# A change to a kernel

A Trainium2 kernel in raw Bass. Each change is traced through the code before it is run; then its result is given, and at the end why.

## The inputs

From the reference program:

~~~python
D_MODEL = 1024
BATCH = 1
SEQ = 512
DEPTH = 1
D_PLE = 256
HEAD_DIM = 64
ROPE_DIM = HEAD_DIM // 4
ROPE_THETA = 500000.0
N_HEADS_A = 8
N_HEADS_B = 8
WIDTH_A = N_HEADS_A * HEAD_DIM
WIDTH_B = N_HEADS_B * HEAD_DIM
N_IDX_HEADS = 8
IDX_DIM = 64
TOPK_MAX = 256
Q_BLOCK = 128
EPS = 1e-6
NEG = -1e30
SPLITS = (WIDTH_A, HEAD_DIM, HEAD_DIM, WIDTH_A,
          N_IDX_HEADS * IDX_DIM, IDX_DIM, N_IDX_HEADS,
          WIDTH_B, WIDTH_B, WIDTH_B, N_HEADS_B, WIDTH_B)
D_IN = sum(SPLITS)
DEPTH_2 = 2
GRID_W = 64
CTX_LEN = 256
D_MIX = D_MODEL
BRANCH_W = D_MIX // 2
A_HEADS = 8
A_QK = BRANCH_W // (2 * A_HEADS)
A_V = 2 * A_QK
CONV_W = 3
C_HEADS = 8
C_HEAD_DIM = BRANCH_W // C_HEADS
NA_KH = 8
NA_KW = 16
D_GROUPS = 8
D_GROUP_W = BRANCH_W // D_GROUPS
ROPE_BASE = 10000.0
N_EVEN = (DEPTH_2 + 1) // 2
N_ODD = DEPTH_2 // 2
EVEN_IN = 8 * BRANCH_W
ODD_IN = 6 * BRANCH_W
_drawn_inputs = setup_inputs
def setup_inputs(seed=0):
    out = dict(first_inputs(seed))
    for name, value in second_inputs(seed + 1).items():
        if name != "x":
            out[name + "_2"] = value
    return out
def setup_inputs(seed=0):
    import zlib
    import numpy as np
    out = dict(_drawn_inputs(seed))
    spreads = {}
    factors = {'g_post': 13.034,
     'g_ple': 17.108,
     'lam_a_2': 64.0,
     'subln_a_2': 34.301,
     'rpb_c_2': 38.17,
     'b_mod_2': 7.485,
     'norm_pre_2': 2.787,
     'norm_post_2': 3.896}
    for name, (base, spread) in spreads.items():
        noise = np.random.default_rng([zlib.crc32(name.encode()), seed]).standard_normal(out[name].shape)
        drawn = base * np.exp(spread * noise) if base else spread * noise
        out[name] = __import__('jax').numpy.asarray(drawn.astype(out[name].dtype))
    for name, factor in factors.items():
        out[name] = (out[name] * factor).astype(out[name].dtype)
    return out
~~~

## The kernel

This version passes the check below. Parts that the changes do not touch are left out, as marked.

~~~python
from contextlib import ExitStack
import numpy as np
import concourse.bass as bass
from concourse import mybir
F32 = mybir.dt.float32
F32R = mybir.dt.float32r
ALU = mybir.AluOpType
ACT = mybir.ActivationFunctionType
AX = mybir.AxisListType
P = 128
S = 512
L = 256
D = 1024
NK = D // P
ST = S // P
LT = L // P
HEADS = 8
TOPK = S // 4
EPS = 1e-6
NEG = -1e30
# ... lines 21 to 35 left out
GUEST = {host: mod for host, mod in zip(HOSTS, MODS)}
# ... lines 37 to 46 left out
COL = {}
# ... lines 48 to 57 left out
    ident = np.eye(P)
# ... lines 59 to 90 left out
def lay_out(a):
# ... lines 92 to 143 left out
    bias = np.full((HEADS, 2, 64, 14, 64), NEG, f)
# ... lines 145 to 158 left out
class Attention:
    def __init__(self, tiles, keys, maps, wide):
        self.tiles, self.keys, self.maps, self.wide = tiles, keys, maps, wide
        self.duos = [(pair, t) for pair in range(HEADS // 2) for t in range(tiles)]
        self.steps = 2 * len(self.duos)
    def tile(self, i):
        return self.duos[i // 2][1]
    def next_preps(self, i):
        pair, at = divmod(i, 2 * self.tiles)
        at -= 2 * self.tiles - 2 if self.maps == 2 else 2
        return (pair + 1, at) if at in (0, 1) and pair + 1 < HEADS // 2 else None
def build(nc, dram, out):
    with ExitStack() as ctx:
        def sb(name, shape, dt=F32):
            return ctx.enter_context(nc.sbuf_tensor(name, shape, dt))
        def sem(name):
            return ctx.enter_context(nc.semaphore(name))
        XH, XL = (sb(n, [P, NK, S], F32R) for n in ("x_high", "x_low"))
        CH, CL = (sb(n, [P, NK, L], F32R) for n in ("ctx_high", "ctx_low"))
        BH, BL = (sb(n, [P, 4, S], F32R) for n in ("b_high", "b_low"))
        KH, KL = (sb(n, [P, 4, S + L], F32R) for n in ("k_high", "k_low"))
        QM = sb("q_masked", [P, 4, 2, S], F32R)
        CT = sb("decay", [HEADS, 2, S], F32R)
        MASKR = sb("mask_r", [P, 2, P], F32R)
        WH, WL = (sb(n, [P, ROOM, 512], F32R) for n in ("w_high", "w_low"))
        RAW = sb("w_raw", [P, 2, 4, 512])
        MX = sb("mod_x", [P, NK, 4], F32R)
        SQC = sb("squares_sb", [P, len(SQ), P])
        TAB = sb("tables_sb", [P, 2, S])
        COLS = sb("cols_sb", [P, N_COLS])
        SEL = sb("sel_sb", [4, 2 + 2 * P])
        SM = sb("small", [P, 96])
        MC = sb("mod_cols", [P, 2, 16, 2])
        MROW, GROW = (sb(n, [4, 2, 512]) for n in ("mod_rows", "gate_rows"))
        LAM = sb("lam_sb", [P, 4 * 32])
        AR_COLS = 12352
        AR = sb("arena", [P, AR_COLS])
        CHA, CLA = (t[:, :, :].rearrange("p (a two) n -> p a (two n)", two=2) for t in (CH, CL))
        def arena(at, *shape):
            n = int(np.prod(shape))
            assert at + n <= AR_COLS, (at, shape)
            v = AR[:, at:at + n]
            if len(shape) == 2:
                v = v.rearrange("p (a b) -> p a b", a=shape[0])
            if len(shape) == 3:
                v = v.rearrange("p (a b c) -> p a b c", a=shape[0], b=shape[1])
            return v
        PS = ctx.enter_context(nc.psum_tensor("psum", [P, 8 * 512], F32))
        BANK = [PS[:, 512 * b:512 * b + 512] for b in range(8)]
        square = lambda name: SQC[:, SQ[name], :]
        col = lambda name, k=0: COLS[:, COL[name][0] + k:COL[name][0] + k + 1]
        ident = square("ident")
# ... lines 211 to 215 left out
        def sig(name):
            if name not in named:
                named[name] = sem(name)
            return named[name]
        def tile_in(t):
            return sig(f"x_in{t}" if t < ST else f"ctx_in{t - ST}")
        before, begun = {}, {}
        def stage(kind, name, n):
            if (kind, name) not in begun:
                begun[kind, name] = before.get(kind, 0)
# ... lines 226 to 231 stand in the diff
            eng.wait_ge(bank_full[b], n + 1)
            return BANK[b]
        def consumed(eng, key):
            b, n = fills[key]
            eng.wait_ge(bank_free[b], n + 1)
        def frees(ins, key):
            ins.then_inc(bank_free[fills[key][0]], 1)
# ... lines 239 to 273 left out
        A_X = arena(0, ST, D)
# ... lines 275 to 280 left out
        A_WI = arena(7712, 4, 8)
        A_QI = arena(7744, 4, S)
        A_SCW = arena(7744, 3, S)
        A_SC = arena(9792, 3, S)
        A_R = arena(11328, 2, S)
        A_KF = arena(3328, 2, S)
# ... lines 287 to 297 left out
        M_O = arena(0, ST, D)
        M_X = arena(4096, ST, D)
        M_PIN = arena(8192, ST, 256)
# ... lines 301 to 309 stand in the diff
        E_QCP = arena(2048, 2, S)
        E_V = arena(3072, LT + ST, 512)
        E_KF = arena(6144, 4, S)
        E_R = arena(8192, 2, S)
        E_P = arena(6144, 4, S + L)
        E_PT = arena(9216, 4, S + L)
# ... lines 316 to 321 left out
        pair = lambda t: t.rearrange("p (a n) -> p a n", a=2)
        E_ROW = arena(3072, 2, D)
        E_BROW, E_NROW = arena(9216, D), arena(10240, D)
        E_O = arena(6144, ST + LT, D)
        E_X = arena(0, 3, D)
# ... lines 327 to 336 left out
        N_ROW = arena(2048, D)
        N_BROW, N_NROW = arena(4096, D), arena(5120, D)
        N_O = arena(8192, ST, D)
        N_X = arena(3072, 3, D)
        gate_row = lambda layer, i: (MROW if layer else GROW)[:, i % 2, :]
        PAIR_BIAS = lambda h: N_B[:, h % 2, :]
# ... lines 343 to 345 left out
        def _(pe):
# ... lines 347 to 360 left out
            def next_bank(key):
                turn[0] += 1
                return open_bank(key, (turn[0] - 1) % 8)
            def fills_bank(mm, key):
                mm.then_inc(bank_full[fills[key][0]], 1)
            used, tied = [0], {}
            by_k = lambda hi, lo, n: [(hi[:, k, :], lo[:, k, :]) for k in range(n)]
            X, C, B, CA, MXS = (by_k(*p) for p in ((XH, XL, NK), (CH, CL, NK), (BH, BL, 4), (CHA, CLA, 4), (MX, MX, NK)))
            split = lambda name: lambda k: pe.wait_ge(sig(name), k + 1)
            turned = lambda name: lambda k: consumed(pe, (name, k))
            due = []
            def unit(chunk, k, x, c=None):
# ... lines 373 to 377 left out
                for i, (kind, j, a, b) in enumerate(spec):
                    key = (chunk, i)
                    acc = next_bank(key) if k == 0 else BANK[fills[key][0]]
                    hi, lo = (c if kind.endswith("c") else x)[k]
# ... lines 382 to 398 left out
                    for n, (l, r) in enumerate(passes):
                        mm = pe.matmul(o, l, r, start=(k == 0 and n == 0 and kind != "fc"),
# ... lines 401 to 403 left out
                if k < len(units) - 1:
                    used[0] += 1
                    mm.then_inc(w_used, 1)
# ... lines 407 to 410 left out
            def turn_due():
                while due:
                    layer, i = due.pop()
                    consumed(pe, (f"mod{layer}_{i}", 0))
                    acc = next_bank(("modT", layer, i))
                    for j in range(4):
                        mm = pe.matmul(acc[:, 2 * j:2 * j + 2], MROW[:, i % 2, P * j:P * j + P], SEL[:, 0:2],
                                       start=True, stop=True)
                    fills_bank(mm, ("modT", layer, i))
            def gemm(chunk, x, c=None, ready=None):
                n = len(UNITS[chunk])
                for k in range(n):
                    if ready:
                        ready(k)
                    unit(chunk, k, x, c)
                    if chunk in GUEST:
                        unit("mod%d_%d" % GUEST[chunk], k, MXS)
                    if k == min(3, n - 2):
                        turn_due()
                if chunk in GUEST and GUEST[chunk][1] < 4:
                    due.append(GUEST[chunk])
            def turns(name, tiles, src, n_k):
                for k in range(n_k):
                    acc = next_bank((name, k))
# ... lines 435 to 440 stand in the diff
                    acc = next_bank((name, i))
                    fills_bank(pe.matmul(acc[:, :], square(perm), q, start=True, stop=True), (name, i))
            def scores(key, bank, prep, t, kh, kl, extra=()):
                pe.wait_ge(sig("qm"), prep + 1)
                qh, ql = (QM[:, slot_of(prep), n, P * t:P * t + P] for n in range(2))
                n_keys = kh.shape[-1]
                acc = (open_bank if n_keys <= 512 else open_two)(key, bank)
                for c0 in range(0, n_keys, 512):
                    part = slice(c0, min(c0 + 512, n_keys))
                    passes = [(qh, kh[:, part], c0), (ql, kh[:, part], c0), (qh, kl[:, part], c0), *extra]
                    for n, (l, r, c) in enumerate(passes):
                        mm = pe.matmul(acc[:, c:c + r.shape[-1]], l, r, start=n == 0, stop=n == len(passes) - 1)
                fills_bank(mm, key)
                qm_last[prep] = key
            def attention(name, keys_of, v_of, p_of, pt_of, extra=lambda head, t, w: ()):
# ... lines 456 to 462 left out
                def turn(i):
# ... lines 464 to 467 left out
                    for c in range(0, n, 4):
                        key = (name, "T", i, c)
                        acc = open_bank(key, 4 + (i % 2 if a.wide <= 512 else c // 4))
                        for kt in range(c, min(n, c + 4)):
                            mm = pe.transpose(acc[:, P * (kt - c):P * (kt - c) + P],
                                              p_of(i)[:, P * kt:P * kt + P], ident)
                        fills_bank(mm, key)
                def values(i):
# ... lines 476 to 486 left out
                    acc = BANK[fills[key][0]]
                    for kt in range(*((0, middle) if half == 0 else (middle, n))):
                        for hh in range(2):
                            mm = pe.matmul(acc[64 * hh:64 * hh + 64, 0:P], v_of(2 * pr + hh, kt),
# ... lines 491 to 507 left out
                        values(i)
                        score(i + lead, 1)
                turn(a.steps - 1)
                for i in range(a.steps, a.steps + 3):
                    values(i)
            pe.wait_ge(sig("consts_in"), 16 * 5)
            pe.wait_ge(sig("xn"), ST)
            turns("xT", ST, A_X, NK)
            gemm("keys", X, ready=turned("xT"))
            gemm("qi", X)
            gemm("qa", X)
            rotate("rope_a", ROPE_A, "perm_a")
            pe.wait_ge(sig("ki_split"), 1)
            for h in range(HEADS):
                for t in range(1, ST):
# ... lines 523 to 537 left out
            def decay(head, t, w):
                one = MASKR[0:HEADS, 0, head:head + 1].broadcast_to((HEADS, P))
# ... lines 540 to 546 left out
            gemm("ma1", X)
            gemm("ba0", CA, ready=split("oa_lo"))
            gemm("ba1", CA)
            gemm("mb0", X)
            gemm("mb1", X)
            gemm("bb0", B, ready=split("ob_lo"))
            gemm("bb1", B)
            gemm("wo0", X, ready=split("mrg_lo"))
            gemm("wo1", X)
            pe.wait_ge(sig("p_in"), 16)
            turns("pT", ST, M_PIN, 2)
            gemm("ple0", B, ready=turned("pT"))
            gemm("ple1", B)
# ... lines 560 to 565 stand in the diff
                for i in (4, 5):
                    consumed(pe, (f"mod{layer}_{i}", 0))
                    for v in range(2 - layer):
                        key = ("modG", layer, i, v)
# ... lines 570 to 580 stand in the diff
            gemm("e_v", X, C)
            pe.wait_ge(sig("ke_lo"), 4)
            for j in range(2):
                consumed(pe, ("e_k", 4 + j))
            for i in range(ST + LT):
# ... lines 586 to 591 left out
            for i in range(6):
                pe.wait_ge(sig("sq"), i + 1)
                acc = next_bank(("ms", i))
                fills_bank(pe.matmul(acc[:, :], square("ones_blk"), E_SQ[:, i, :], start=True, stop=True),
                           ("ms", i))
            for chunk in ("e_ga", "cb", "ub", "bb", "gc"):
                gemm(chunk, X, C)
            gate_rows(0)
            mixed = [(BH[:, k, :], BL[:, k, :]) for k in range(4)] + X[4:]
# ... lines 601 to 612 stand in the diff
                consumed(pe, ("n_k", i))
            for i in range(ST + LT):
                consumed(pe, ("n_v", i))
            attention("n", keys, lambda head, kt: N_V[:, kt, 64 * head:64 * head + 64],
                      lambda i: N_P[:, i % 3, :], lambda d, hh, kt: N_PT[:, 2 * (d % 2) + hh, P * kt:P * kt + P])
            for chunk in ("gn", "ud", "gd"):
                gemm(chunk, X)
            gemm("dft0", B, ready=turned("ud"))
            gemm("dft1", B)
            for j in range(4):
                for i in range(2):
                    consumed(pe, (f"dft{i}", j))
                acc = next_bank(("fmix", j))
# ... lines 626 to 642 left out
        def _(sp):
# ... lines 644 to 646 left out
            sp.dma_start(COLS[:, :], dram["cols"]).then_inc(sig("consts_in"), 16)
            sp.dma_start(TAB[:, :, :], dram["tables"][0:2].rearrange("a p n -> p a n")).then_inc(sig("consts_in"), 16)
            sp.dma_start(SEL[:, :], dram["sel"]).then_inc(sig("consts_in"), 16)
            sp.dma_start(LAM[:, :], dram["lam"].broadcast_to((P, P))).then_inc(sig("consts_in"), 16)
            for g in range(N_GRANULES):
# ... lines 652 to 654 left out
                sp.dma_start(RAW[:, g % 2, :, :].rearrange("p a n -> p (a n)"),
                             dram["stream"][g]).then_inc(raw_in[g % 2], 16)
        SSQ, NEGMAX, ROWSUM, RINV, TOP8 = 0, 16, 24, 32, 40
        scr = lambda c, n=1: SM[:, c:c + n]
        @block.scalar
        def _(act):
            at = [0]
            def high(upto):
                while at[0] <= min(upto, N_UNITS - 1):
# ... lines 664 to 668 left out
                    act.copy(WH[:, u % ROOM, :], RAW[:, (u // 4) % 2, u % 4, :]).then_inc(w_hi, 1)
                    at[0] += 1
            def ahead(chunk):
                high(UNITS[chunk][-1] + ROOM - 1)
            def link(ins):
                n = act_step[0] = act_step[0] + 1
# ... lines 675 to 687 stand in the diff
                   .then_inc(root_made, 1)
            def guest_rows(host):
                layer, i = GUEST[host]
                key = (f"mod{layer}_{i}", 0)
                ps = filled(act, key)
                if (layer, i) in ((0, 4), (0, 5)):
# ... lines 694 to 701 left out
            def prep(name, head, m, q, mask, width=S):
# ... lines 703 to 705 left out
                act.activation(QM[:, slot_of(p), 0, 0:width], q, ACT.Copy, scale=mask).then_inc(sig("qm_hi"), 1)
# ... lines 707 to 711 left out
            for n in range(2):
                act.copy(MASKR[:, n, :], SQC[:, n, :]).then_inc(sig("mask_r"), 1)
# ... lines 714 to 836 left out
            for half, name in enumerate(("ma", "mb")):
# ... lines 838 to 844 left out
                for c in range(2):
                    ahead(f"{('ba', 'bb')[half]}{c}")
                    if half:
                        for j in range(4 * c, 4 * c + 4):
                            act.wait_ge(sig("mrg"), j + 1)
                            act.copy(XH[:, j, :], M_MG[:, 8 + j, :]).then_inc(sig("mrg_hi"), 1)
            act.wait_ge(sig("mrg_lo"), 8)
            for t in range(ST):
                act.dma_start(M_X[:, t, :], dram["x"][P * t:P * t + P, :]).then_inc(sig(f"x_in{t}"), 16)
            act.dma_start(M_PIN[:, :, :], dram["p"].rearrange("(t p) n -> p t n", p=P)).then_inc(sig("p_in"), 16)
            for r, v in enumerate((M_GPOST, M_GPLE)):
                act.dma_start(v, dram["rows"][r:r + 1, :].broadcast_to((P, D))).then_inc(sig("norm_rows_in"), 16)
# ... lines 857 to 865 left out
                consumed(act, ("wo1", t))
            rms("o", ST, lambda t: M_O[:, t, :], o_ready, M_JUNK)
            for k in range(2):
# ... lines 869 to 874 stand in the diff
                    ps = filled(act, (f"ple{c}", t))
                    frees(act.copy(M_O[:, t, 512 * c:512 * c + 512], ps[:, :]), (f"ple{c}", t))
# ... lines 877 to 883 stand in the diff
                    ps = filled(act, (f"pg{c}", t))
                    if i >= 2:
                        act.wait_ge(sig("ge"), i - 1)
# ... lines 887 to 906 stand in the diff
                ps = filled(act, ("e_q", i))
                q = E_QT[:, i, :] if i < 4 else E_QCP[:, i - 4, :]
                frees(act.activation(q, ps[:, :], ACT.Copy, scale=32 ** -0.5), ("e_q", i))
            ahead("e_k")
            for i in range(6):
# ... lines 912 to 914 left out
                else:
                    p = 2 * (i - 4)
                    act.copy(KH[:, p:p + 2, 0:L], pair(ps)).then_inc(sig("kc_hi"), 1)
# ... lines 918 to 921 left out
            for j in range(4):
                act.wait_ge(sig("rope_e_out"), 5 + j)
                act.copy(KH[:, j, L:L + S], E_KF[:, j, :]).then_inc(sig("ke_hi"), 1)
            def exps_two(name):
                def f(i, t, m):
# ... lines 927 to 931 left out
                    frees(act.activation(E_P[:, 2 * (i % 2) + m, 0:w], PS[:, 512 * b:512 * b + w], ACT.Exp,
                                         bias=scr(NEGMAX + c), accum_out=scr(ROWSUM + c)), key)
# ... lines 934 to 975 left out
            act.dma_start(E_BROW, dram["rows"][4:5, :].broadcast_to((P, D))).then_inc(sig("gate_rows0_in"), 16)
            act.dma_start(E_NROW, dram["rows"][2:3, :].broadcast_to((P, D))).then_inc(sig("gate_rows0_in"), 16)
            act.wait_ge(sig("x2_out"), 16 * ST)
            for t in range(3):
                src = dram["x2"][P * t:P * t + P, :]
                act.dma_start(E_X[:, t, :], src).then_inc(tile_in(t), 16)
            act.wait_ge(sig("row0"), 4)
            ahead("eo0")
            for c in range(2):
                if c:
                    ahead("eo1")
                for t in range(ST + LT - 2 * c):
                    ps = filled(act, (f"eo{c}", t))
                    frees(act.copy(E_O[:, t, 512 * c:512 * c + 512], ps[:, :]), (f"eo{c}", t))
            def e_ready(t):
                consumed(act, ("eo0", t))
                consumed(act, ("eo1", t))
            rms("eo", ST + LT, lambda t: E_O[:, t, :], e_ready, M_JUNK, c=0)
            for t in range(3, ST + LT):
# ... lines 995 to 1014 stand in the diff
                p = 2 * (i - 4)
                hi, k = (KH[:, i, 0:S], ps) if i < 4 else (KH[:, p:p + 2, S:S + L], pair(ps))
                act.copy(hi, k).then_inc(sig("nk_hi"), 1)
# ... lines 1018 to 1021 left out
            def exps_n(i, t, m):
# ... lines 1023 to 1030 left out
                if t == ST - 1 and i // (2 * ST) + 1 < HEADS // 2:
                    h = 2 * (i // (2 * ST)) + hh
                    act.dma_start(PAIR_BIAS(h), dram["bias"][h + 2]).then_inc(sig(f"bias_in{hh}"), 16)
# ... lines 1034 to 1039 left out
            for j in range(4):
                act.wait_ge(sig("gn_g"), j + 1)
                act.copy(KH[:, j, 0:S], N_QT[:, j, :]).then_inc(sig("nix_hi"), 1)
# ... lines 1043 to 1056 left out
            for j in range(4):
                consumed(act, ("fmix", j))
                act.copy(XH[:, 4 + j, :], N_Y[:, j, :]).then_inc(sig("nix_hi"), 1)
            act.wait_ge(sig("nix_lo"), 8)
            act.dma_start(N_BROW, dram["rows"][5:6, :].broadcast_to((P, D))).then_inc(sig("gate_rows1_in"), 16)
            act.dma_start(N_NROW, dram["rows"][3:4, :].broadcast_to((P, D))).then_inc(sig("gate_rows1_in"), 16)
            act.wait_ge(sig("row1"), 2)
            for t in range(3):
                act.dma_start(N_X[:, t, :], dram["x3"][P * t:P * t + P, :]).then_inc(sig(f"x_in{t}"), 16)
            act.dma_start(N_QT[:, 0:2, :].rearrange("p a n -> p (a n)"), dram["x3"][P * 3:P * 4, :]).then_inc(sig("x_in3"), 16)
# ... lines 1067 to 1075 left out
            for t in range(ST):
                act.wait_ge(sig("x4"), t + 1)
                act.dma_start(out[P * t:P * t + P, :], N_O[:, t, :]).then_inc(sig("stored"), 16)
            act.wait_ge(sig("stored"), 16 * ST)
        @block.vector
        def _(dve):
            dve_step = [0]
            def link(ins):
# ... lines 1084 to 1093 stand in the diff
                qm = QM[:, slot_of(p), :, 0:width]
                dve.scalar_tensor_tensor(qm[:, 1, :], q, mask, qm[:, 0, :].bitcast(F32), ALU.mult,
                                         ALU.subtract).then_inc(sig("qm"), 1)
            def low(out, x, hi, hi_name, n):
                dve.wait_ge(sig(hi_name), n)
                return dve.tensor_tensor(out, x, hi.bitcast(F32), ALU.subtract)
            rms("x", ST)
            for t in range(ST):
                dve.wait_ge(sig(f"x_in{t}"), 16)
                dve.tensor_scalar(A_X[:, t, :], A_X[:, t, :], scr(SSQ + t), None, ALU.mult).then_inc(sig("xn"), 1)
# ... lines 1104 to 1134 left out
            for i, (q, src) in enumerate(ROPE_A):
# ... lines 1136 to 1139 left out
                if i == 1:
                    for n in range(2):
                        dve.wait_ge(sig("rope_a_out"), n + 1)
                        ins = low(BL[:, n, :], A_KF[:, n, :], BH[:, n, :], "ki_hi", n + 1)
# ... lines 1144 to 1151 left out
            for h in range(HEADS):
                if h + 1 < HEADS:
                    prep_i(h + 1)
                for t in range(1, ST):
                    i, w = 3 * h + t - 1, P * (t + 1)
                    consumed(dve, ("i", i))
                    r, acc = A_R[:, i % 2, 0:w], A_SC[:, t - 1, 0:w]
                    if h == 0:
                        ins = dve.tensor_scalar(acc, r, A_WI[:, t, h:h + 1], None, ALU.mult)
                    else:
                        dve.wait_ge(sig("idx_sum"), i - 2)
                        ins = dve.scalar_tensor_tensor(acc, r, A_WI[:, t, h:h + 1], acc, ALU.mult, ALU.add)
                    ins.then_inc(sig("idx_sum"), 1)
            def topk(t):
# ... lines 1166 to 1168 left out
                src = sc
                for _ in range(TOPK // 8):
                    link(dve.max(best, src))
                    link(dve.match_replace(work, best, src, TAKEN))
                    src = work
# ... lines 1174 to 1277 left out
            for c, name, q, hi, lo in (("ga", "oa", A_QA, CHA, CLA), ("gb", "ob", A_QB, BH, BL)):
# ... lines 1279 to 1285 left out
                for j in range(4):
                    dve.wait_ge(sig(f"{name}_g"), j + 1)
                    low(lo[:, j, :], q[:, j, :], hi[:, j, :], f"{name}_hi", j + 1).then_inc(sig(f"{name}_lo"), 1)
            modulation(0, (0, 1, 2))
            for half, name in enumerate(("ba", "bb")):
                for j in range(8):
# ... lines 1292 to 1298 left out
                    if half:
                        consumed(dve, key)
                        dve.tensor_tensor(g, g, M_MG[:, j, :], ALU.add).then_inc(sig("mrg"), 1)
                        dve.wait_ge(sig("mrg"), j + 1)
                        low(XL[:, j, :], g, XH[:, j, :], "mrg_hi", j + 1).then_inc(sig("mrg_lo"), 1)
            modulation(1, (0,))
# ... lines 1305 to 1318 stand in the diff
            modulation(1, (1,))
# ... lines 1320 to 1327 stand in the diff
                    consumed(dve, (f"pg{c}", t))
# ... lines 1329 to 1361 stand in the diff
                frees(low(KL[:, p, 0:L], pair(ps), KH[:, p, 0:L], "kc_hi", i + 1), ("e_k", 4 + i))
            dve.wait_ge(sig("tab_e_in"), 16)
            for i, (q, src) in enumerate(ROPE_E):
                consumed(dve, src)
# ... lines 1366 to 1368 left out
            for j in range(4):
                dve.wait_ge(sig("rope_e_out"), 5 + j)
                low(KL[:, j, L:L + S], E_KF[:, j, :], KH[:, j, L:L + S], "ke_hi", j + 1).then_inc(sig("ke_lo"), 1)
# ... lines 1372 to 1449 left out
            low_mixed([(XH[:, 4 + j, :], XL[:, 4 + j, :], E_Y[:, j, :]) for j in range(4)],
                      [(CH[:, 4 + 2 * p:6 + 2 * p, :], CL[:, 4 + 2 * p:6 + 2 * p, :], pair(E_YCP[:, p, :])) for p in range(2)], 6)
            dve.wait_ge(sig("mix_lo"), 12)
            dve.wait_ge(sig("gate_rows0_in"), 32)
            modulation(0, (4, 5), (lambda v: E_ROW[:, v, :], E_BROW, E_NROW))
# ... lines 1455 to 1478 stand in the diff
                part = (slice(None), i, slice(0, S)) if i < 4 else (slice(None), p, slice(S, S + L))
                frees(low(KL[part], ps if i < 4 else pair(ps), KH[part], "nk_hi", i + 1), ("n_k", i))
            for t in range(LT):
                ps = filled(dve, ("n_v", ST + t))
                frees(dve.tensor_copy(N_V[:, ST + t, :], ps[:, :]), ("n_v", ST + t))
            def max_n(i, t, m):
# ... lines 1485 to 1491 left out
                bias = PAIR_BIAS(hh)[:, 64 * (6 - 2 * t):64 * (14 - 2 * t)]
# ... lines 1493 to 1508 left out
            for j in range(4):
                low(KL[:, j, 0:S], N_QT[:, j, :], KH[:, j, 0:S], "nix_hi", j + 1).then_inc(sig("nix_lo"), 1)
# ... lines 1511 to 1521 left out
            for j in range(4):
                consumed(dve, ("fmix", j))
                low(XL[:, 4 + j, :], N_Y[:, j, :], XH[:, 4 + j, :], "nix_hi", 5 + j).then_inc(sig("nix_lo"), 1)
            dve.wait_ge(sig("gate_rows1_in"), 32)
            modulation(1, (4, 5), (lambda v: N_ROW, N_BROW, N_NROW))
# ... lines 1527 to 1540 stand in the diff
    from concourse.bass_utils import run_bass_kernel_spmd
    nc = bacc.Bacc("TRN2", target_bir_lowering=False, num_devices=1)
    arrays = lay_out(inputs)
    dram = {n: nc.dram_tensor(n, arrays[n].shape, F32, kind="ExternalInput").ap() for n in INPUTS}
    for n in ("x2", "x3"):
        dram[n] = nc.dram_tensor(n + "_kept", (S, D), F32, kind="Internal").ap()
# ... lines 1547 to 1550 left out
~~~

## The check

Each version is built for the chip and then run in the instruction-level simulator with its race detector on. The run must end, and the outputs must be finite and agree with the reference within bounds. A version can fail by a data race, a semaphore race, a deadlock, NaN or inf, wrong values, a read of memory that it has not written, or a refusal by the build. The simulator fills memory that was never written with NaN and refuses most reads of bytes that still belong to an earlier tile.

## Change 1, to the kernel above

~~~diff
--- before.py
+++ after.py
@@ -226,6 +226,7 @@
                 before[kind] = begun[kind, name] + n
             return sig(kind), begun[kind, name]
         fills, count, turn = {}, [0] * 8, [0]
+        globals()["FILLS"] = fills
         unit_done = {}
         def filled(eng, key):
             b, n = fills[key]
@@ -301,9 +302,10 @@
         M_TMP = arena(8192, 2, S)
         M_GPOST = arena(9216 + 1024, D)
         M_GPLE = arena(10240 + 1024, D)
-        M_JUNK = TAB[:, :, :].rearrange("p a n -> p (a n)")
+        M_JUNK = QM[:, 0, :, :].rearrange("p a n -> p (a n)")
+        G_TC = TAB[:, :, :]
         G_XN = arena(0, ST, D)
-        G_CX = arena(10240, LT, D)
+        G_CX = arena(9216, LT, D)
         G_T = arena(8192, 4, S)
         E_QT = arena(0, 4, S)
         E_QC = arena(2048, 4, L)
@@ -435,6 +437,14 @@
                     for t in range(tiles):
                         mm = pe.transpose(acc[:, P * t:P * t + P], src[:, t, P * k:P * k + P], ident)
                     fills_bank(mm, (name, k))
+            def turn_pairs(name, src):
+                for p in range(NK // 2):
+                    acc = next_bank((name, p))
+                    for k in range(2):
+                        for t in range(LT):
+                            c = L * k + P * t
+                            mm = pe.transpose(acc[:, c:c + P], src[:, t, P * (2 * p + k):P * (2 * p + k) + P], ident)
+                    fills_bank(mm, (name, p))
             def rotate(name, tiles, perm):
                 for i, (q, src) in enumerate(tiles):
                     consumed(pe, src)
@@ -560,6 +570,8 @@
             pe.wait_ge(sig("x1"), ST)
             turns("x1T", ST, M_X, NK)
             gemm("pg0", X, ready=turned("x1T"))
+            pe.wait_ge(sig("cn"), LT)
+            turn_pairs("cT", G_CX)
             gemm("pg1", X)
             turn_due()
             def gate_rows(layer):
@@ -570,11 +582,9 @@
                         acc = next_bank(key)
                         fills_bank(pe.matmul(acc[:, :], SEL[:, 2 + P * v:2 + P * v + P], gate_row(layer, i),
                                              start=True, stop=True), key)
-            pe.wait_ge(sig("cn"), LT)
-            turns("cT", LT, G_CX, NK)
             pe.wait_ge(sig("x2n"), ST)
             turns("x2T", ST, G_XN, NK)
-            pe.wait_ge(sig("cT_lo"), NK)
+            pe.wait_ge(sig("cT_lo"), NK // 2)
             gemm("e_q", X, C, ready=split("x2T_lo"))
             gemm("e_k", X, C)
             rotate("rope_e", ROPE_E, "perm_e")
@@ -601,12 +611,12 @@
             mixed_c = [(KH[:, k, 0:L], KL[:, k, 0:L]) for k in range(4)] + C[4:]
             gemm("eo0", mixed, mixed_c, ready=lambda k: pe.wait_ge(sig("mix_lo"), 3 * (k // 2) + 3))
             gemm("eo1", mixed, mixed_c)
-            pe.wait_ge(sig("c3n"), LT)
-            turns("c3T", LT, E_O[:, ST:, :], NK)
             pe.wait_ge(sig("x3n"), ST)
             turns("x3T", ST, G_XN, NK)
-            pe.wait_ge(sig("c3T_lo"), NK)
             gemm("n_q", X, ready=split("x3T_lo"))
+            pe.wait_ge(sig("c3n"), LT)
+            turn_pairs("c3T", E_O[:, ST:, :])
+            pe.wait_ge(sig("c3T_lo"), NK // 2)
             gemm("n_k", X, C)
             gemm("n_v", X, C)
             for i in range(6):
@@ -675,13 +685,20 @@
                 ins.then_inc(sig("act_step"), 1)
                 act.wait_ge(sig("act_step"), n)
             act_step = [0]
-            def rms(name, n, src, ready, junk, c=SSQ, width=D):
+            def rms(name, n, src, ready, junk, c=SSQ, width=D, each=False):
                 squares_summed, b = stage("squares_summed", name, n)
                 for t in range(n):
                     ready(t)
                     if b + t:
                         act.wait_ge(squares_summed, b + t)
                     act.activation(junk, src(t), ACT.Square, accum_out=scr(c + t)).then_inc(squares_summed, 1)
+                    if each:
+                        root_made, r = stage("root_made", name, n)
+                        act.wait_ge(squares_summed, b + t + 1)
+                        act.activation(scr(c + t), scr(c + t), ACT.Sqrt, bias=col("eps"), scale=1.0 / width)\
+                           .then_inc(root_made, 1)
+                if each:
+                    return
                 act.wait_ge(squares_summed, b + n)
                 root_made, b = stage("root_made", name, 1)
                 act.activation(scr(c, n), scr(c, n), ACT.Sqrt, bias=col("eps"), scale=1.0 / width)\
@@ -869,6 +886,8 @@
                 ps = filled(act, ("pT", k))
                 act.copy(BH[:, k, :], ps[:, :]).then_inc(sig("pT_hi"), 1)
             act.wait_ge(sig("x1"), ST)
+            for t in range(LT):
+                act.dma_start(G_CX[:, t, :], dram["ctx"][P * t:P * t + P, :]).then_inc(sig(f"ctx_in{t}"), 16)
             for c in range(2):
                 ahead(f"ple{c}")
                 for t in range(ST):
@@ -877,7 +896,14 @@
             for k in range(NK):
                 ps = filled(act, ("x1T", k))
                 act.copy(XH[:, k, :], ps[:, :]).then_inc(sig("x1T_hi"), 1)
+            rms("cx", LT, lambda t: G_CX[:, t, :], lambda t: act.wait_ge(sig(f"ctx_in{t}"), 16), M_JUNK, c=8)
+            def affine_pairs(name):
+                for p in range(NK // 2):
+                    consumed(act, (name, p))
+                    act.copy(CH[:, 2 * p:2 * p + 2, :], pair(G_TC[:, p % 2, :])).then_inc(sig(f"{name}_hi"), 1)
             for c in range(2):
+                if c:
+                    affine_pairs("cT")
                 ahead(f"pg{c}")
                 for t in range(ST):
                     i = 4 * c + t
@@ -887,20 +913,15 @@
                     frees(act.activation(M_TMP[:, i % 2, :], ps[:, :], ACT.Sigmoid), (f"pg{c}", t))
                 guest_rows(f"pg{c}")
             rms("e", ST, lambda t: M_O[:, t, :], lambda t: act.wait_ge(sig("ge"), 5 + t), M_JUNK)
-            act.wait_ge(sig("x2"), ST)
+            def affine_split(name):
+                for k in range(NK):
+                    consumed(act, (name, k))
+                    act.copy(XH[:, k, :], G_T[:, k % 4, :]).then_inc(sig(f"{name}_hi"), 1)
+            rms("x2", ST, lambda t: M_X[:, t, :], lambda t: act.wait_ge(sig("x2"), t + 1), M_JUNK, each=True)
             for t in range(ST):
                 act.dma_start(dram["x2"][P * t:P * t + P, :], M_X[:, t, :]).then_inc(sig("x2_out"), 16)
-            for t in range(LT):
-                act.dma_start(G_CX[:, t, :], dram["ctx"][P * t:P * t + P, :]).then_inc(sig(f"ctx_in{t}"), 16)
-            def affine_split(name, n_k, hi):
-                for k in range(n_k):
-                    consumed(act, (name, k))
-                    act.copy(hi[:, k, :], G_T[:, k % 4, 0:hi.shape[-1]]).then_inc(sig(f"{name}_hi"), 1)
-            rms("x2", ST, lambda t: M_X[:, t, :], lambda t: None, M_JUNK)
-            rms("cx", LT, lambda t: G_CX[:, t, :], lambda t: act.wait_ge(sig(f"ctx_in{t}"), 16), M_JUNK, c=8)
             act.dma_start(TAB[:, :, :], dram["tables"][2:4].rearrange("a p n -> p a n")).then_inc(sig("tab_e_in"), 16)
-            affine_split("cT", NK, CH)
-            affine_split("x2T", NK, XH)
+            affine_split("x2T")
             act.wait_ge(sig("x2_out"), 16 * ST)
             ahead("e_q")
             for i in range(6):
@@ -995,20 +1016,18 @@
                 act.wait_ge(sig("x3"), t - 2)
                 src = dram["x2"][P * t:P * t + P, :] if t < ST else dram["ctx"][P * (t - ST):P * (t - ST) + P, :]
                 act.dma_start(E_X[:, t % 3, :], src).then_inc(tile_in(t), 16)
-            act.wait_ge(sig("x3"), ST)
+            rms("x3", ST + LT, lambda t: E_O[:, t, :], lambda t: act.wait_ge(sig("x3"), t + 1), M_JUNK, c=0, each=True)
             for t in range(ST):
                 act.dma_start(dram["x3"][P * t:P * t + P, :], E_O[:, t, :]).then_inc(sig("x3_out"), 16)
-            act.wait_ge(sig("x3"), ST + LT)
-            rms("x3", ST + LT, lambda t: E_O[:, t, :], lambda t: None, M_JUNK, c=0)
             act.wait_ge(sig("x3_out"), 16 * ST)
-            affine_split("c3T", NK, CH)
-            affine_split("x3T", NK, XH)
+            affine_split("x3T")
             for h in range(2):
                 act.dma_start(PAIR_BIAS(h), dram["bias"][h]).then_inc(sig(f"bias_in{h}"), 16)
             ahead("n_q")
             for i in range(4):
                 ps = filled(act, ("n_q", i))
                 frees(act.activation(N_QT[:, i, :], ps[:, :], ACT.Copy, scale=0.125), ("n_q", i))
+            affine_pairs("c3T")
             ahead("n_k")
             for i in range(6):
                 ps = filled(act, ("n_k", i))
@@ -1084,10 +1103,25 @@
                 dve_step[0] += 1
                 ins.then_inc(sig("dve_step"), 1)
                 dve.wait_ge(sig("dve_step"), dve_step[0])
+            def root_of(name, n, t, c=SSQ):
+                root_made, b = stage("root_made", name, n)
+                dve.wait_ge(root_made, b + t + 1)
+                link(dve.reciprocal(scr(c + t), scr(c + t)))
             def rms(name, n, c=SSQ, width=D):
                 root_made, b = stage("root_made", name, 1)
                 dve.wait_ge(root_made, b + 1)
                 link(dve.reciprocal(scr(c, n), scr(c, n)))
+            weighed = [0]
+            def weigh(name, n, tile, gain):
+                squares_summed, b = stage("squares_summed", name, n)
+                for t in range(n):
+                    dve.wait_ge(squares_summed, b + t + 1)
+                    dve.tensor_tensor(tile(t), tile(t), gain(t), ALU.mult).then_inc(sig("weighed"), 1)
+                weighed[0] += n
+            def add_normed(t, o, x, out, name, c=SSQ):
+                if t == 0:
+                    dve.wait_ge(sig("weighed"), weighed[0])
+                dve.scalar_tensor_tensor(out, o, scr(c + t), x, ALU.mult, ALU.add).then_inc(sig(name), 1)
             def prep(name, head, m, q, mask, width=S):
                 p = prep_of(name, head, m)
                 dve.wait_ge(sig("qm_hi"), p + 1)
@@ -1305,14 +1339,12 @@
             for t in range(ST):
                 ps = filled(dve, ("wo1", t))
                 frees(dve.tensor_copy(M_O[:, t, 512:1024], ps[:, :]), ("wo1", t))
+            dve.wait_ge(sig("norm_rows_in"), 32)
+            weigh("o", ST, lambda t: M_O[:, t, :], lambda t: M_GPOST)
             rms("o", ST)
-            dve.wait_ge(sig("norm_rows_in"), 32)
-            def add_normed(t, o, x, g, name, c=SSQ):
-                link(dve.scalar_tensor_tensor(o, o, scr(c + t), g, ALU.mult, ALU.mult))
-                dve.tensor_tensor(x, x, o, ALU.add).then_inc(sig(name), 1)
             for t in range(ST):
                 dve.wait_ge(sig(f"x_in{t}"), 32)
-                add_normed(t, M_O[:, t, :], M_X[:, t, :], M_GPOST, "x1")
+                add_normed(t, M_O[:, t, :], M_X[:, t, :], M_X[:, t, :], "x1")
             for k in range(2):
                 ps = filled(dve, ("pT", k))
                 frees(low(BL[:, k, :], ps[:, :], BH[:, k, :], "pT_hi", k + 1), ("pT", k))
@@ -1320,8 +1352,29 @@
             for k in range(NK):
                 ps = filled(dve, ("x1T", k))
                 frees(low(XL[:, k, :], ps[:, :], XH[:, k, :], "x1T_hi", k + 1), ("x1T", k))
+            rms("cx", LT, c=8)
+            for t in range(LT):
+                dve.tensor_scalar(G_CX[:, t, :], G_CX[:, t, :], scr(8 + t), None, ALU.mult).then_inc(sig("cn"), 1)
+            def affine_pairs(name, layer):
+                def low_part(p):
+                    t = slice(2 * p, 2 * p + 2)
+                    low(CL[:, t, :], pair(G_TC[:, p % 2, :]), CH[:, t, :], f"{name}_hi", p + 1)\
+                        .then_inc(sig(f"{name}_lo"), 1)
+                for p in range(NK // 2):
+                    ps = filled(dve, (name, p))
+                    if p >= 2:
+                        dve.wait_ge(sig(f"{name}_lo"), p - 1)
+                    for n in range(2):
+                        k, c = 2 * p + n, slice(L * n, L * n + L)
+                        ins = dve.tensor_scalar(G_TC[:, p % 2, c], ps[:, c], MC[:, layer, 8 + k, 1:2],
+                                                MC[:, layer, k, 1:2], ALU.mult, ALU.add)
+                    frees(ins, (name, p))
+                    if p:
+                        low_part(p - 1)
+                low_part(NK // 2 - 1)
             for c in range(2):
                 if c:
+                    affine_pairs("cT", 0)
                     modulation(1, (2,))
                 for t in range(ST):
                     consumed(dve, (f"ple{c}", t))
@@ -1329,33 +1382,33 @@
                     e = M_O[:, t, 512 * c:512 * c + 512]
                     dve.tensor_tensor(e, e, M_TMP[:, t % 2, :], ALU.mult).then_inc(sig("ge"), 1)
             modulation(1, (3,))
+            weigh("e", ST, lambda t: M_O[:, t, :], lambda t: M_GPLE)
             rms("e", ST)
-            dve.wait_ge(sig("norm_rows_in"), 32)
-            for t in range(ST):
-                add_normed(t, M_O[:, t, :], M_X[:, t, :], M_GPLE, "x2")
-            def affine_split(name, layer, v, n_k, hi, lo):
-                w = hi.shape[-1]
+            def normed_out(name, n, tiles, n_x, signal, place, c=SSQ):
+                def one(t):
+                    root_of(name, n, t, c)
+                    dve.tensor_scalar(place(t), tiles(t), scr(c + t), None, ALU.mult)\
+                       .then_inc(sig(signal if t < n_x else "c3n"), 1)
+                return one
+            x2_normed = normed_out("x2", ST, lambda t: M_X[:, t, :], ST, "x2n", lambda t: G_XN[:, t, :])
+            for t in range(ST):
+                add_normed(t, M_O[:, t, :], M_X[:, t, :], M_X[:, t, :], "x2")
+                if t:
+                    x2_normed(t - 1)
+            x2_normed(ST - 1)
+            def affine_split(name, layer):
                 def low_part(k):
-                    low(lo[:, k, :], G_T[:, k % 4, 0:w], hi[:, k, :], f"{name}_hi", k + 1)\
-                        .then_inc(sig(f"{name}_lo"), 1)
-                for k in range(n_k):
+                    low(XL[:, k, :], G_T[:, k % 4, :], XH[:, k, :], f"{name}_hi", k + 1).then_inc(sig(f"{name}_lo"), 1)
+                for k in range(NK):
                     ps = filled(dve, (name, k))
                     if k >= 4:
                         dve.wait_ge(sig(f"{name}_lo"), k - 3)
-                    frees(dve.tensor_scalar(G_T[:, k % 4, 0:w], ps[:, 0:w], MC[:, layer, 8 + k, v:v + 1], MC[:, layer, k, v:v + 1],
+                    frees(dve.tensor_scalar(G_T[:, k % 4, :], ps[:, :], MC[:, layer, 8 + k, 0:1], MC[:, layer, k, 0:1],
                                             ALU.mult, ALU.add), (name, k))
                     if k:
                         low_part(k - 1)
-                low_part(n_k - 1)
-            rms("x2", ST)
-            for t in range(ST):
-                dve.tensor_scalar(G_XN[:, t, :], M_X[:, t, :], scr(SSQ + t), None, ALU.mult).then_inc(sig("x2n"), 1)
-            rms("cx", LT, c=8)
-            for t in range(LT):
-                dve.tensor_scalar(G_CX[:, t, :], G_CX[:, t, :], scr(8 + t), None, ALU.mult).then_inc(sig("cn"), 1)
-            affine_split("cT", 0, 1, NK, CH, CL)
-            dve.wait_ge(sig("cT_lo"), NK)
-            affine_split("x2T", 0, 0, NK, XH, XL)
+                low_part(NK - 1)
+            affine_split("x2T", 0)
             for i in range(2):
                 ps = filled(dve, ("e_k", 4 + i))
                 p = slice(2 * i, 2 * i + 2)
@@ -1455,24 +1508,20 @@
             for t in range(ST + LT - 2, ST + LT):
                 ps = filled(dve, ("eo1", t))
                 frees(dve.tensor_copy(E_O[:, t, 512:1024], ps[:, :]), ("eo1", t))
+            dve.wait_ge(sig("row0"), 4)
+            weigh("eo", ST + LT, lambda t: E_O[:, t, :], lambda t: E_ROW[:, t // ST, :])
             rms("eo", ST + LT, c=0)
-            dve.wait_ge(sig("row0"), 4)
+            x3_normed = normed_out("x3", ST + LT, lambda t: E_O[:, t, :], ST, "x3n",
+                                   lambda t: G_XN[:, t, :] if t < ST else E_O[:, t, :], c=0)
             for t in range(ST + LT):
-                o = E_O[:, t, :]
                 dve.wait_ge(tile_in(t), 48 if t < ST else 32)
-                link(dve.scalar_tensor_tensor(o, o, scr(t), E_ROW[:, t // ST, :], ALU.mult, ALU.mult))
-                dve.tensor_tensor(o, o, E_X[:, t % 3, :], ALU.add).then_inc(sig("x3"), 1)
-            rms("x3", ST + LT, c=0)
-            dve.wait_ge(sig("x3"), ST + LT)
-            for t in range(ST):
-                dve.tensor_scalar(G_XN[:, t, :], E_O[:, t, :], scr(t), None, ALU.mult).then_inc(sig("x3n"), 1)
-            for t in range(LT):
-                o = E_O[:, ST + t, :]
-                dve.tensor_scalar(o, o, scr(ST + t), None, ALU.mult).then_inc(sig("c3n"), 1)
+                add_normed(t, E_O[:, t, :], E_X[:, t % 3, :], E_O[:, t, :], "x3")
+                if t:
+                    x3_normed(t - 1)
+            x3_normed(ST + LT - 1)
             dve.wait_ge(sig("x3_out"), 16 * ST)
-            affine_split("c3T", 1, 1, NK, CH, CL)
-            dve.wait_ge(sig("c3T_lo"), NK)
-            affine_split("x3T", 1, 0, NK, XH, XL)
+            affine_split("x3T", 1)
+            affine_pairs("c3T", 1)
             for i in range(6):
                 ps = filled(dve, ("n_k", i))
                 p = slice(2 * (i - 4), 2 * (i - 4) + 2)
@@ -1527,14 +1576,13 @@
             for t in range(ST):
                 ps = filled(dve, ("oo1", t))
                 frees(dve.tensor_copy(N_O[:, t, 512:1024], ps[:, :]), ("oo1", t))
+            dve.wait_ge(sig("row1"), 2)
+            weigh("oo", ST, lambda t: N_O[:, t, :], lambda t: N_ROW)
             rms("oo", ST)
-            dve.wait_ge(sig("row1"), 2)
-            for t in range(ST):
-                o = N_O[:, t, :]
+            for t in range(ST):
                 x = N_X[:, t, :] if t < 3 else N_QT[:, 0:2, :].rearrange("p a n -> p (a n)")
                 dve.wait_ge(sig(f"x_in{t}"), 64)
-                link(dve.scalar_tensor_tensor(o, o, scr(t), N_ROW, ALU.mult, ALU.mult))
-                dve.tensor_tensor(o, o, x, ALU.add).then_inc(sig("x4"), 1)
+                add_normed(t, N_O[:, t, :], x, N_O[:, t, :], "x4")
 INPUTS = ("stream", "x", "ctx", "p", "cols", "rows", "squares", "tables", "sel", "lam", "bias")
 def kernel(**inputs):
     import concourse.bacc as bacc
~~~

### Trace

1. Hunks in order.
- `globals()["FILLS"] = fills`: a Python name only, with no instruction behind it.
- `M_JUNK` moves from `TAB` to `QM[:, 0, :, :]`. `G_TC` names `TAB`. `G_CX` moves to columns 9216..11264.
- PE gains `turn_pairs`: four 128-column transposes per bank, four fills per context turn. The cT turns move between pg0 and pg1, and the c3T turns move after n_q.
- ACT `rms` gains `each`, which takes one root per tile (`root_made`, n increments).
- ACT loads ctx after x1 and runs rms cx before pg0. `affine_pairs` comes before pg1, x2 uses `each=True`, and the tables load stays after it.
- ACT x3 uses `each=True` after the E_X reload loop, and c3T moves after n_q.
- DVE gains `root_of`, `weigh`, `add_normed` (now one instruction) and `normed_out`. The x1, x2, x3 and x4 paths use them, with normalisation interleaved one tile behind for x2 and x3.

2. Do the new `G_CX` bytes clash? `M_GPOST` is 10240..11264, inside `G_CX`. Its only reader is now `weigh("o", ...)`, and `add_normed` at t=0 waits for `weighed`≥4 before any `x1` increment. The ctx DMA follows `act.wait_ge(sig("x1"), ST)`. `M_GPLE` begins at 11264 and `M_TMP`/`M_PIN` end at 9216, so neither overlaps. `G_T` (8192..10240) overlaps `G_CX`, but x2T writes it only after DVE has passed `filled` for every cT bank.

3. Is the junk target legal and ordered? `QM[:, 0]` gives 2×512 = 1024 columns, matching D. Each Square waits for the previous one, and the root waits for the last. Attention a and b have finished with QM before wo1 banks fill, and PE completes matmuls in program order. Uses of `M_JUNK` in left-out lines cannot be judged.

4. Semaphore bases. `stage` registers each name once, so repeated calls inside the `each` loop keep one base. ACT opens o, cx, e, x2, and DVE asks with the same n: 1 for plain rms, ST for x2, ST + LT for x3. `weighed` reaches 4, 8, 14, 18, matching `weighed[0]`.

5. Can the PE bank rotation lock around cT? Number the fills from pg0: pg0 takes 0..4, cT 5..8, pg1 9..13, the due modT 14. cT fill 8 needs fill 0, freed by ACT's sigmoid before ACT enters `affine_pairs`. pg1 fill 13 needs fill 5, the first cT bank, which DVE's `affine_pairs` frees; that waits only on cT banks and ACT copies. Nothing in `affine_pairs` depends on pg1, so pg1 proceeds.

6. `affine_pairs`. p=0 and p=1 write the two halves of `G_TC`. p=2 waits `cT_lo`≥1, so half 0's low part is complete. ACT's copy of half 0 precedes that low part through `cT_hi`. p=3 waits `cT_lo`≥2. `pair` gives [P, 2, 256], matching `CH[:, 2p:2p+2, :]`. The last `cT_lo` is 4 = NK // 2, which PE awaits. The tables DMA into `TAB` comes after ACT has waited on `ge`≥5, and DVE issues those multiplies after the low parts.

7. The x2 interleave. DVE: `add_normed(0)` makes x2=1, `add_normed(1)` makes x2=2, then `x2_normed(0)` waits for the first x2 root. ACT enters `rms("x2", ..., each=True)` directly after rms e; it waits x2≥1, squares, waits, takes the root and increments. DVE goes on. A middle trip needs x2≥3, given by `add_normed(2)` before `x2_normed(1)`. The last trip needs x2≥4, given by `add_normed(3)` before `x2_normed(2)`. The store DMAs follow the loop and wait on nothing DVE still owes. `G_XN[t]` is the same memory as `M_O[t]`, already read by `add_normed(t)`, whose x2 increment led to the root. This shape drains.

8. Does the x3 interleave drain the same way? ACT's order differs. Before its rms x3 stands `for t in range(3, ST + LT):` with `act.wait_ge(sig("x3"), t - 2)` and a DMA into `E_X[:, t % 3, :]`. The trips are t=3 (x3≥1), t=4 (x3≥2) and t=5 (x3≥3). Only then comes `rms("x3", ST + LT, ..., each=True)`.

9. DVE at the same place:
- t=0: `tile_in(0)` is met by the early loads; `add_normed` makes x3=1; `if t` is false.
- t=1: `add_normed` makes x3=2, then `x3_normed(0)` calls `root_of`, whose `dve.wait_ge(root_made, b + t + 1)` needs the first x3 root.
- t=2 would make x3=3, but it stands behind that wait.

10. Put together, ACT passes t=3 and t=4 and stops at t=5, because x3 is 2 and it needs 3. DVE is at `root_made` ≥ b+1, and the only increments above b come from ACT's x3 rms, behind the stopped wait. Could an earlier name supply the count? `before` gives x3 the base after every earlier root, all earlier increments are inside b, and only "oo" comes later. Could another engine raise x3? In the printed code only `add_normed(..., "x3")` on DVE does. The cycle closes on every schedule.

11. Behind that wait lies a second fault. `x3_normed(0)` writes `G_XN[:, 0, :]`, columns 0..1024, the same bytes as `E_X[:, 0, :]`, into which ACT has already started tile 3's DMA at x3≥1. `G_XN[:, 3, :]` also lies on `E_ROW` slot 0, though `weigh` has finished with that. The old code wrote `G_XN` only after x3 reached ST + LT. The DVE wait keeps this write from ever issuing, so the race cannot come first.

12. Remaining places. The x4 path has no interleave: `weigh`, `rms("oo")`, then `add_normed` with reads of `N_X`. c3T after n_q matches across PE, ACT and DVE: n_q needs only X, ACT frees n_q before its `affine_pairs("c3T")`, and DVE's follows `affine_split("x3T", 1)`.

13. Weighing: the layer 0 changes up to x2 close in the printed lines. At x3, ACT waits for a third tile while DVE waits for the first root, which ACT issues only after that wait. This is certain and is met before the E_X/G_XN overlap can act. The forecast is a deadlock.

Verdict before the run: it deadlocks (chance of passing: 3 in 100).

### Result

The version deadlocked.

~~~text
DeadlockException: Deadlock detected!
simulate(): machine quiescent with 18 timeline(s) still parked — deadlock:
  core 0 I-10397: parked on SemWait { wait: SyncWait { sync_type: semaphore, id: 118, ant_name: Some("w_hi"), wait_mode: sem_ge_imm, wait_value: Some(312), wait_reg: None }, receive_overhead_ns: 35 }
  core 0 I-10832: parked on SemWait { wait: SyncWait { sync_type: semaphore, id: 118, ant_name: Some("w_hi"), wait_mode: sem_ge_imm, wait_value: Some(312), wait_reg: None }, receive_overhead_ns: 0 }
  core 0 I-13059: parked on SemWait { wait: SyncWait { sync_type: semaphore, id: 205, ant_name: Some("x3"), wait_mode: sem_ge_imm, wait_value: Some(3), wait_reg: None }, receive_overhead_ns: 4 }
  core 0 I-16162: parked on SemWait { wait: SyncWait { sync_type: semaphore, id: 155, ant_name: Some("root_made"), wait_mode: sem_ge_imm, wait_value: Some(10), wait_reg: None }, receive_overhead_ns: 7 }
[cut]
~~~

## Trying a fix

Step 10 found it: `x3` at 3 is ACT's trip t=5, and `root_made` at 10 is `x3_normed(0)` over nine earlier roots. The message is cut. Normalising three tiles behind cures the cycle and, with no new space, step 11's overlap, which reordering ACT's loads alone would expose.

~~~diff
--- before.py
+++ after.py
@@ -1517,7 +1517,9 @@
                 dve.wait_ge(tile_in(t), 48 if t < ST else 32)
                 add_normed(t, E_O[:, t, :], E_X[:, t % 3, :], E_O[:, t, :], "x3")
-                if t:
-                    x3_normed(t - 1)
-            x3_normed(ST + LT - 1)
+                if t >= 3:
+                    dve.wait_ge(sig("x3"), t + 1)
+                    x3_normed(t - 3)
+            for t in range(ST + LT - 3, ST + LT):
+                x3_normed(t)
             dve.wait_ge(sig("x3_out"), 16 * ST)
             affine_split("x3T", 1)
~~~

DVE raises `x3` to 3 before it asks for a root, so ACT finishes its loads and reaches `rms`. `G_XN[:, 0, :]` is written only after tile 3 has been read from those bytes, and tiles 1 and 2 follow alike. The six roots and both signal counts stay. The remaining risk is a hidden fault after `x3`: the bias loads now precede the `c3T` turns, and where `N_B` lies is not printed. Chance of passing: 77 in 100.

The patched version passed the check.

The run confirms that normalising three tiles behind ends the cycle and that no fault shows later in the simulator; the patched version was not run on a chip. The fault is cured. Given up is the x3 interleave one tile behind; the x2 one stays. The added `dve.wait_ge(sig("x3"), t + 1)` was not tested alone, so its need is not proven. The place of `N_B` is still not printed; the pass shows only that the simulator met no fault at the bias loads.

## Why change 1 failed

The deciding rule comes from the code: each engine meets its waits in its own order, so a count that two engines hand back and forth must be reachable from what each does before its own wait. Before the change DVE added all six tiles without asking for an x3 root, so ACT's reload loop always drained. The Trainium skill's page on debugging hangs lists unsatisfiable semaphore waits as a cause, so a chip would hang too.

The trace in hindsight. The forecast was right. Steps 8 to 10 decided it and hold. The message also fixes the base that step 10 left as b: it is 9.

Step 11's overlap never acted in the failing version. The patched version keeps `G_XN` on the bytes of `E_X` and orders the write instead: tile 0 is normalised only after `add_normed` has read tile 3 there, and tiles 1 and 2 wait in the same way for tiles 4 and 5.

Step 5 took the due modT and the guest fills from the left-out host table, and step 3 rested partly on left-out users of QM. The deadlock settles neither; the pass of the patched version makes trouble there unlikely.

To carry over. When per-tile results are handed back between two engines, at whatever lag, list each engine's waits in program order and check that no older loop on the producer, such as a buffer reload, needs more consumer steps than the consumer can take before its first result. If the lag is then changed or the loops are merged, recheck that outputs do not land in buffers that are still being reloaded or read.
